# A change to a kernel

A Trainium2 kernel in raw Bass. Each change is traced through the code before it is run; then its result is given, and at the end why.

## The inputs

From the reference program:

~~~python
D_MODEL = 1024
BATCH = 1
SEQ = 1024
DEPTH = 2
GRID_W = 64
CTX_LEN = 256
N_MIXERS = 4
EPS = 1e-6
ROPE_THETA = 10000.0
BLOCK = 128
N_FOURIER_GROUPS = 4
FOURIER_GROUP = D_MODEL // N_FOURIER_GROUPS
CONV_WIDTH = 3
MLA_HEADS = 16
MLA_Q_RANK = 256
MLA_KV_RANK = 128
MLA_NOPE = 128
MLA_ROPE = 64
MLA_V = 128
MLA_SCALE = (MLA_NOPE + MLA_ROPE) ** -0.5
GQA_Q_HEADS = 16
GQA_KV_HEADS = 4
GQA_GROUP = GQA_Q_HEADS // GQA_KV_HEADS
GQA_HEAD_DIM = 64
GQA_SCALE = GQA_HEAD_DIM ** -0.5
WINDOW = 128
N_EXPERTS = 16
N_EXPERT_GROUPS = 4
EXPERTS_PER_GROUP = N_EXPERTS // N_EXPERT_GROUPS
TOP_K = 2
EXPERT_FF = 256
N_FOURIER_LAYERS = (DEPTH + 3) // N_MIXERS
N_CONV_LAYERS = (DEPTH + 2) // N_MIXERS
N_MLA_LAYERS = (DEPTH + 1) // N_MIXERS
N_GQA_LAYERS = DEPTH // N_MIXERS
kernel_name = "hybrid_interleaved_diffusion_backbone"
~~~

The reference program's inputs, by name, type and shape:

~~~text
x: float32 [1, 1024, 1024]
c: float32 [1, 1024]
ctx: float32 [1, 256, 1024]
c_ctx: float32 [1024]
w_ada: float32 [2, 1024, 6144]
b_ada: float32 [2, 6144]
norm_mix: float32 [2, 1024]
norm_ffn: float32 [2, 1024]
fourier_w_out: float32 [1, 1024, 1024]
conv_w_in: float32 [1, 1024, 3072]
conv_w: float32 [1, 3, 1024]
conv_w_out: float32 [1, 1024, 1024]
mla_w_in: float32 [0, 1024, 448]
mla_q_norm: float32 [0, 256]
mla_kv_norm: float32 [0, 128]
mla_w_uq: float32 [0, 256, 3072]
mla_w_ukv: float32 [0, 128, 4096]
mla_q_gain: float32 [0, 192]
mla_k_gain: float32 [0, 192]
mla_w_out: float32 [0, 2048, 1024]
gqa_w_in: float32 [0, 1024, 1536]
gqa_q_gain: float32 [0, 64]
gqa_k_gain: float32 [0, 64]
gqa_sink: float32 [0, 16]
gqa_w_out: float32 [0, 1024, 1024]
router_w: float32 [1024, 16]
router_bias: float32 [16]
moe_w_gate: float32 [2, 16, 1024, 256]
moe_w_up: float32 [2, 16, 1024, 256]
moe_w_down: float32 [2, 16, 256, 1024]
~~~

## The kernel

This version passes the check below. Parts that the changes do not touch are left out, as marked.

~~~python
import numpy as np
from contextlib import ExitStack
import concourse.bass as bass
from concourse import mybir
P = 128
SEQ, D = 1024, 1024
NT = SEQ // P
NC = D // P
BANK = 512
GROUPS, GROUP = 4, 256
EXPERTS, EGROUPS, PER_GROUP, TOP = 16, 4, 4, 2
FF = 256
PAIRS = SEQ * TOP
MAX_SLOTS = (PAIRS + EXPERTS * (P - 1)) // P
ADA = 6 * D
ADA_ROWS = 2
ADA_BLOCK = D * ADA_ROWS // (D // P)
# ... lines 18 to 40 left out
def shape_constants():
# ... lines 42 to 48 left out
    e = np.arange(EXPERTS)
    t[:, C_TRI:C_TRI + EXPERTS ** 2] = (e[None, :] < e[:, None]).reshape(-1)
    t[:, C_STEP:C_STEP + NT] = P * np.arange(NT)
    t[:, C_STEP] = -1
    for m, (first, step) in enumerate(TILES):
# ... lines 54 to 58 left out
def backbone(nc, x, c, w_ada, b_ada, norm_mix, norm_ffn, fourier_w_out, conv_w_in, conv_w, conv_w_out,
# ... lines 60 to 63 left out
    ds = bass.ds
    def sem(name):
        return top.enter_context(nc.semaphore(name))
# ... lines 67 to 74 left out
        def put(self, name, shape, dt=f32):
            t = nc.alloc_sbuf_tensor_at(name, shape, dt, offset=self.at)
            self.at += (width(shape) + 31) // 32 * 32
            return t
# ... lines 79 to 82 left out
    X = keep.put("X", [P, NT, D])
    XS = [keep.put(f"XS{i}", [P, D]) for i in range(2)]
    ROWS = keep.put("ROWS", [P, 4, D])
# ... lines 86 to 88 left out
    RW = keep.put("RW", [P, NC, EXPERTS])
    RB = keep.put("RB", [P, EXPERTS])
# ... lines 91 to 101 left out
    SEID = keep.put("SEID", [P, MAX_SLOTS + 1], i32)
    POSI = keep.put("POSI", [P, TOP, NT], u32)
    ENDI = keep.put("ENDI", [P, EXPERTS], i32)
    SQ = keep.put("SQ", [P, D])
    ada_at = keep.at
    ACC = keep.put("ACC", [P, ADA])
    WA = [keep.put(f"WA{i}", [P, ADA_ROWS, D]) for i in range(2)]
# ... lines 109 to 112 left out
    FAB = r.put("FAB", [P, 2, D])
    FAA = r.put("FAA", [P, 2, D])
    r = Region(fourier_at)
    XN = r.put("XN", [P, NT, D])
    fold_at = r.at
    FB = r.put("FB", [P, 4, D])
    fa_at = r.at
    FA = r.put("FA", [P, 4, D])
    tables_at = r.at
    TB = r.put("TB", [P, N_TABLE])
    ef_at = r.at
    EF = [r.put(f"EF{i}", [P, 2, 2, N_FREQ]) for i in range(2)]
    assert r.at <= base + width(arena.shape) - 32, (r.at - base, width(arena.shape))
    r = Region(fa_at)
    FAAB = r.put("FAAB", [P, D])
    FAAA = r.put("FAAA", [P, D])
    WAE = Region(ef_at).put("WAE", [P, 2, ADA_ROWS, D])
    FT = Region(fourier_at).put("FT", [P, NC, SEQ])
    WF = Region(fold_at).put("WF", [P, NC, D])
    VS = Region(ada_at - width(SQ.shape)).put("VS", [P, 2, N_FOLD])
    ST = Region(ada_at - width(SQ.shape)).put("ST", [EXPERTS, SEQ])
    r = Region(phase)
    RAW = r.put("RAW", [P, 2, 2, NC, FF])
    scratch_at = r.at
    WH = [r.put(f"WH{i}", [P, 2, NC, FF], f32r) for i in range(2)]
    WL = [r.put(f"WL{i}", [P, 2, NC, FF], f32r) for i in range(2)]
    XTL = r.put("XTL", [P, NC, P], f32r)
    SG = r.put("SG", [P, FF])
    assert r.at <= base + width(arena.shape) - 32, (r.at - base, width(arena.shape))
    r = Region(base)
    WDR = r.put("WDR", [P, 2, FF // P, D])
# ... lines 144 to 156 stand in the diff
    H = [r.put(f"H{i}", [P, D]) for i in range(4)]
    HTM = [r.put(f"HTM{i}", [P, NC, P]) for i in range(2)]
    r = Region(scratch_at + 2 * width(WH[0].shape))
    SMALL = r.put("SMALL", [P, 24, NT, EXPERTS])
    TINY = r.put("TINY", [P, 24, 40])
    ROWHOT = r.put("ROWHOT", [P, TOP * NT, P])
    SLOTHOT = r.put("SLOTHOT", [P, TOP * NT, 2, MAX_SLOTS])
    assert r.at <= base + width(arena.shape) - 32, (r.at - base, width(arena.shape))
    r = Region(phase)
    HTH = r.put("HTH", [P, NC, SEQ], f32r)
    HTL = r.put("HTL", [P, NC, SEQ], f32r)
    zt_at = r.at
    ZT = r.put("ZT", [P, NC, SEQ])
    u_at = r.at
    U = r.put("U", [P, SEQ + 2])
    assert r.at <= base + width(arena.shape) - 32, (r.at - base, width(arena.shape))
    NF = Region(u_at).put("NF", [P, D])
    rows_at = base + width(X.shape) + 2 * width(XS[0].shape)
    r = Region(rows_at)
    WINL = [r.put(f"WINL{i}", [P, NC, P], f32r) for i in range(2)]
    WINH = [r.put(f"WINH{i}", [P, NC, P], f32r) for i in range(2)]
    r = Region(rows_at)
    WINR = [r.put(f"WINR{i}", [P, NC, P]) for i in range(2)]
    r = Region(ada_at - width(SQ.shape))
    CB = [r.put(f"CB{i}", [P, BANK]) for i in range(2)]
# ... lines 182 to 185 left out
    XN2 = Region(zt_at).put("XN2", [P, NT, D])
    WOR = Region(phase).put("WOR", [P, NC, D])
    r = Region(phase)
    WOL, WOH = r.put("WOL", [P, NC, D], f32r), r.put("WOH", [P, NC, D], f32r)
    r = Region(ada_at + width(ACC.shape))
    ZH = [r.put(f"ZH{i}", [P, NC, P], f32r) for i in range(2)]
    ZL = [r.put(f"ZL{i}", [P, NC, P], f32r) for i in range(2)]
    PS = top.enter_context(nc.psum_tensor("PS", [P, 8, BANK], f32))
    def bank(i, n=1):
        return PS[:, i:i + n, :].rearrange("p b n -> p (b n)")
    h_dram = [nc.dram_tensor(f"h_dram{i}", [SEQ, D], f32, kind="Internal").ap() for i in range(2)]
    x_dram = [nc.dram_tensor(f"x_dram{i}", [SEQ + P, D], f32, kind="Internal").ap() for i in range(2)]
    consts_in, small_in, c_in, tables_in = sem("consts_in"), sem("small_in"), sem("c_in"), sem("tables_in")
    vectors_in, vectors_tr, warm = sem("vectors_in"), sem("vectors_tr"), sem("warm")
    bias_in, norm_row_in, out_done = (
        sem(n) for n in ("bias_in", "norm_row_in", "out_done"))
    wf_in = [sem(f"wf_in{i}") for i in range(GROUPS)]
    wout_in = [sem(f"wout_in{i}") for i in range(4)]
    x_in = [sem(f"x_in{i}") for i in range(4)]
    res_in = [sem(f"res_in{i}") for i in range(NT)]
    wa_in = [sem(f"wa_in{i}") for i in range(4)]
    win_in = [sem(f"win_in{i}") for i in range(2)]
    h_stored = [sem(f"h_stored{i}") for i in range(4)]
    gathered = [[sem(f"gathered{layer}_{i}") for i in range(2)] for layer in range(2)]
# ... lines 210 to 216 stand in the diff
    (y_added, moe_done, scores_T, pt_scaled, rs_ready, scaled, acc_clear, wa_used, silu_c, sq_done, var_ready, sd_ready, folds, cols_mm, cols_ready, step1_mm, pt_act,
     pt_dve, ef_ready, step2_mm, vs_ready, ft_act, ft_dve, rows_mm, row_evac, y_mm, x_ready, h_ready, h_tr,
     hT_ready, router_mm, scores_tr, mask_ready, rank_mm, hot_ready, table_mm, routed, xt_tr, xt_act, xt_dve,
     gu_mm, silu_g, he_ready, he_tr, yd_mm, yo_ready, xn2_ready, conv_tr, hT_act,
     win_free, wout_high, wout_low, z_high, z_low, win_high, win_low, hT_high, hT_dve, cin_mm, cb_ready, bb_ready, u_ready, z_ready, u_zero) = (
        sem(n) for n in ("y_added moe_done scores_T pt_scaled rs_ready scaled acc_clear wa_used silu_c sq_done var_ready sd_ready folds cols_mm cols_ready step1_mm "
                         "pt_act pt_dve ef_ready step2_mm vs_ready ft_act ft_dve rows_mm row_evac y_mm x_ready "
                         "h_ready h_tr hT_ready router_mm scores_tr mask_ready rank_mm hot_ready table_mm routed "
                         "xt_tr xt_act xt_dve gu_mm silu_g he_ready he_tr yd_mm yo_ready "
                         "xn2_ready conv_tr hT_act win_free wout_high wout_low z_high z_low win_high win_low hT_high hT_dve cin_mm cb_ready bb_ready u_ready z_ready u_zero").split())
    odd_mm, pt_odd_done = sem("odd_mm"), sem("pt_odd_done")
    act_step, dve_step = sem("act_step"), sem("dve_step")
    block = top.enter_context(nc.Block())
    ODD_BANKS = (0, 1, 4, 5)
    PAIR_LOOPS = (MAX_SLOTS - 3) // 2
    PARTS = (1, 2, 0)
    NORMS = ((0, 1, 2, 3), (4, 5), (6,), (7,))
    ADA_MIXER = 2 * D // ADA_BLOCK
    ADA_EARLY = ADA_MIXER // 4
    ADA_LOADS = ADA_EARLY + (N_ADA - ADA_MIXER) // 2
    WA_ALL = [WA[0][:], WA[1][:], WAE[:, 0], WAE[:, 1]]
    ALWAYS = PAIRS // P // 2
    PIECES = 4
    HALF = EXPERTS // 2
    def piece_of(t, i):
        return t[:, :, 2 * i:2 * i + 2, :].rearrange("p j c f -> p j (c f)")
    def down_part(e, f):
        return WDR[:, ds(e & 1, 1), f, :].rearrange("p r n -> p (r n)")
    def raw_piece(e, i):
        return RAW[:, ds(e & 1, 1), :, 2 * i:2 * i + 2, :].rearrange("p r j c f -> p (r j) (c f)")
# ... lines 247 to 250 left out
    def load_ada(sp, layer, piece, pair, par):
        src = w_ada[layer].rearrange("(p k) n -> p k n", k=NC)[:, ADA_ROWS * pair:ADA_ROWS * (pair + 1), ds(piece * D, D)]
# ... lines 253 to 255 left out
    def rows_of(t, layer, m):
        first, step = (m * P, 1) if layer else TILES[m]
        return t[ds(first, P, step=step), :]
# ... lines 259 to 261 left out
    def slots_used(engine):
        return engine.value_load(SEID[0:1, MAX_SLOTS:MAX_SLOTS + 1], min_val=PAIRS // P, max_val=MAX_SLOTS)
    @block.sync
    def _(sp):
# ... lines 266 to 283 left out
        sp.sem_inc(raw_in[1], 32)
        sp.sem_inc(down_in[1], 16)
        def end_of(e):
            return sp.value_load(ENDI[0:1, ds(e, 1)], min_val=1, max_val=MAX_SLOTS)
        def load_gate_up(layer, e, par):
            for j, w in enumerate((moe_w_gate, moe_w_up)):
                src = w[layer].rearrange("e d f -> (e d) f")[ds(e * D, D), :].rearrange("(p c) f -> p c f", p=P)
                sp.dma_start(RAW[:, par, j], src).then_inc(raw_in[par], 16)
        def load_down(layer, e, par):
            src = moe_w_down[layer].rearrange("e f d -> (e f) d")[ds(e * FF, FF), :].rearrange("(f p) d -> p f d", p=P)
            sp.dma_start(WDR[:, par], src).then_inc(down_in[par], 16)
        for layer in range(2):
# ... lines 296 to 307 left out
            def after_down(e):
                sp.wait_ge(yd_mm, end_of(e) + b)
# ... lines 310 to 322 left out
            after_down(EXPERTS - 3)
            load_down(layer, EXPERTS - 1, 1)
            if layer == 0:
                def load_win(j, part, par):
                    src = conv_w_in[0].rearrange("(c p) (s n) -> p c s n", p=P, s=3)[:, :, part, ds(j * P, P)]
# ... lines 328 to 343 left out
                with sp.Fori(1, NC // 2) as i:
                    for k in range(2):
                        for n in range(3):
                            sp.wait_ge(cin_mm, 6 * i + (3 * k + n - 1))
                            sp.sem_inc(win_free, 1)
# ... lines 349 to 362 left out
    def _(pool):
# ... lines 364 to 376 left out
        def scatter(layer, s):
            pool.wait_ge(yo_ready, s + (layer * MAX_SLOTS + 1))
            if s:
                pool.wait_ge(y_scattered[layer], 16 * s)
                pool.sem_inc(y_added, 1)
# ... lines 382 to 389 left out
        for layer in range(2):
# ... lines 391 to 405 left out
            for i in range(PAIR_LOOPS):
# ... lines 407 to 413 left out
                with pool.Else():
                    pool.wait_ge(y_added, 2 * i + (layer * MAX_SLOTS - 1))
                    pool.sem_inc(y_added, 2)
# ... lines 417 to 420 left out
            with pool.Else():
                pool.wait_ge(y_scattered[layer], (used + (used & 1)) * 16)
                pool.sem_inc(y_added, MAX_SLOTS - 2 * PAIR_LOOPS)
            pool.sem_inc(y_added, 1)
            pool.sem_inc(moe_done, 1)
    @block.scalar
    def _(act):
# ... lines 428 to 455 left out
        for t in range(4, NT):
            nc.scalar.activation(XN[:, t, :], XN[:, t, :], ACT.Copy, scale=RS[:, t:t + 1]).then_inc(scaled, 1)
        def pt_odd(dt):
            act.wait_ge(odd_mm, dt + 1)
            nc.scalar.activation(PT[:, dt, :, 0:256], bank(ODD_BANKS[dt % 4]).rearrange("p (s n) -> p s n", s=2),
                                 ACT.Copy).then_inc(pt_odd_done, 1)
        def pt_evac(dt):
            act.wait_ge(step1_mm, dt + 1)
            nc.scalar.activation(PT[:, dt, :, 512:640], bank(3)[:, 0:256].rearrange("p (s n) -> p s n", s=2),
                                 ACT.Copy).then_inc(pt_act, 1)
        def pt_scale(g):
            act.wait_ge(pt_dve, 2 * g + 1)
            nc.scalar.activation(PT[:, 2 * g], PT[:, 2 * g], ACT.Copy,
                                 scale=AC[:, 1, 2 * g:2 * g + 1]).then_inc(pt_scaled, 1)
        def mix_evac(ch):
# ... lines 471 to 474 left out
            nc.scalar.activation(VS[:, ch % 2, :], bank(b + 1)[:, 0:N_FOLD], ACT.Copy).then_inc(vs_ready, 1)
            nc.scalar.activation(FT[:, ch, 768:1024].rearrange("p (b n) -> p b n", b=2), PS[:, b:b + 2, N_FOLD:BANK],
                                 ACT.Copy).then_inc(ft_act, 1)
# ... lines 478 to 499 left out
        for m, (first, step) in enumerate(TILES):
            act.dma_start(X[:, m, :], x_rows[ds(first, P, step=step), :]).then_inc(res_in[m], 16)
        def row_evac_act(n, row, b):
            act.wait_ge(rows_mm, n)
            nc.scalar.activation(row, bank(b, 2), ACT.Copy).then_inc(row_evac, 1)
        row_evac_act(1, G1, 6)
        def tile_high(m):
            if m >= 2:
                act.wait_ge(y_mm, NT + m - 1)
            nc.scalar.activation(ZH[m % 2][:], tile_of(ZT, m), ACT.Copy).then_inc(z_high, 1)
        for layer in range(2):
# ... lines 511 to 515 left out
            def transposed(m):
# ... lines 517 to 519 left out
                nc.scalar.activation(HTM[m % 2][:].rearrange("p c n -> p (c n)"), bank(4, 2),
                                     ACT.Copy).then_inc(hT_ready, 1)
# ... lines 522 to 538 left out
            square_of(6)
            for m in range(2, 6):
                transposed(m)
            root(NORMS[2])
            transposed(6)
            square_of(7)
            root(NORMS[3])
            transposed(7)
            for half in range(2):
                act.wait_ge(router_mm, layer * NT + 4 * half + 4)
                nc.scalar.activation(ST[:, half * BANK:(half + 1) * BANK], bank(6 + half)[0:EXPERTS, :],
                                     ACT.Sigmoid).then_inc(scores_T, 1)
            b = layer * MAX_SLOTS
            def xt_high(s):
                act.wait_ge(xt_tr, s + (b + 1))
                nc.scalar.activation(XTH[:].rearrange("p c n -> p (c n)"), bank(0, 2),
                                     ACT.Copy).then_inc(xt_act, 1)
            def weights_high(s, par, pieces=range(PIECES)):
                e = act.value_load(SEID[0:1, ds(s, 1)], min_val=0, max_val=EXPERTS - 1)
                if 0 in pieces:
                    act.wait_ge(raw_in[0], even_loaded(e, layer, 32))
                    act.wait_ge(raw_in[1], odd_loaded(e, layer, 32))
                for i in pieces:
                    nc.scalar.activation(piece_of(WH[par], i), raw_piece(e, i), ACT.Copy).then_inc(w_high, 1)
# ... lines 563 to 574 stand in the diff
                nc.scalar.activation(SG[:], bank(2)[:, 0:FF], ACT.Silu).then_inc(silu_g, 1)
            def slot(s, par):
                down_high(s - 1)
                weights_high(s + 1, 1 - par, (2, 3))
                gate(s)
                xt_high(s + 1)
                weights_high(s + 2, par, (0, 1))
            def load_ada_block(q, k):
                act.wait_ge(wa_used, 4 * q + (N_ADA + k - 1))
                load_ada(act, 1, q, k, k % 2)
            act.wait_ge(routed, layer + 1)
            used = slots_used(act)
            weights_high(0, 0)
            weights_high(1, 1)
            xt_high(0)
            act.wait_ge(gu_mm, b + 1)
            if layer:
                act.wait_ge(he_ready, b)
            nc.scalar.activation(SG[:], bank(2)[:, 0:FF], ACT.Silu).then_inc(silu_g, 1)
            xt_high(1)
            weights_high(2, 0, (0, 1))
            if layer == 0:
                with act.Fori(0, ADA_MIXER // 4) as q:
                    for k in range(4):
                        slot(4 * q + (1 + k), 1 - k % 2)
                        load_ada_block(q, k)
            with act.Fori(0 if layer else ADA_MIXER // 2, ALWAYS) as i:
                for k in range(2):
                    slot(2 * i + (1 + k), 1 - k)
            with act.Fori(ALWAYS, PAIR_LOOPS) as i:
                with act.If(used > 2 * i):
                    for k in range(2):
# ... lines 607 to 616 stand in the diff
                gate(MAX_SLOTS - 2)
                xt_high(MAX_SLOTS - 1)
                down_high(MAX_SLOTS - 2)
                gate(MAX_SLOTS - 1)
                down_high(MAX_SLOTS - 1)
            with act.Else():
                act.wait_ge(w_high, 2 * PIECES * PAIR_LOOPS + ((b + 3) * PIECES - 2))
                act.sem_inc(silu_g, 2)
# ... lines 625 to 631 stand in the diff
                        act.wait_ge(x_back[m], 16)
                        squares(X[:, m, :], m)
                    root(tiles)
                def high(n, par, loads, used):
                    if used is not None:
                        act.wait_ge(cin_mm, used)
                    act.wait_ge(win_in[par], loads * 16)
                    nc.scalar.activation(WINH[par][:], WINR[par][:], ACT.Copy).then_inc(win_high, 1)
                high(0, 0, 1, None)
                high(1, 1, 1, None)
                for ch in range(NC):
                    act.wait_ge(conv_tr, ch + 1)
                    if ch >= 2:
                        act.wait_ge(hT_dve, ch - 1)
                    nc.scalar.activation(HTF[ch % 2][:], bank(6 - 2 * (ch % 2), 2), ACT.Identity,
                                         scale=AC[:, 1, ch:ch + 1], bias=AC[:, 0, ch:ch + 1]).then_inc(hT_act, 1)
                def c_gate(j):
                    act.wait_ge(cin_mm, 3 * j + 1)
                    act.wait_ge(u_ready, 2 * j)
                    for half in range(2):
                        nc.scalar.activation(CB[half][:], bank(3 * half), ACT.Copy).then_inc(cb_ready, 1)
                def b_gate(j, read):
                    act.wait_ge(cin_mm, 3 * j + 3)
                    if read is not None:
                        act.wait_ge(z_ready, read)
                    for half in range(2):
                        nc.scalar.activation(BB[:, half * BANK:(half + 1) * BANK], bank(3 * half + 2),
                                             ACT.Copy).then_inc(bb_ready, 1)
                act.wait_ge(cin_mm, 1)
                for half in range(2):
                    nc.scalar.activation(CB[half][:], bank(3 * half), ACT.Copy).then_inc(cb_ready, 1)
# ... lines 663 to 686 left out
                for q in range(4):
                    act.wait_ge(wout_in[q], 16)
                    nc.scalar.activation(WOH[:, 2 * q:2 * q + 2, :], WOR[:, 2 * q:2 * q + 2, :],
                                         ACT.Copy).then_inc(wout_high, 1)
    @block.vector
    def _(dve):
        V = nc.vector
# ... lines 694 to 699 left out
        def rstd(tiles=range(NT)):
# ... lines 701 to 705 left out
            V.tensor_scalar(var, SS[:, cols], 1.0 / D, EPS, ALU.mult, ALU.add).then_inc(var_ready, 1)
# ... lines 707 to 714 left out
        for t in range(4):
            dve.wait_ge(scaled, t + 1)
            V.scalar_tensor_tensor(out=FB[:, t, :], in0=XN[:, t, :], scalar=RS[:, t:t + 1], in1=XN[:, t + 4, :],
                                   op0=ALU.mult, op1=ALU.subtract).then_inc(folds, 1)
# ... lines 719 to 722 left out
        V.tensor_tensor(FAB[:], FA[:, 0:2, :], FA[:, 2:4, :], ALU.subtract).then_inc(folds, 1)
        link(V.tensor_tensor(FAA[:], FA[:, 0:2, :], FA[:, 2:4, :], ALU.add))
        dve.wait_ge(folds, 5)
        V.tensor_tensor(FAAB[:], FAA[:, 0, :], FAA[:, 1, :], ALU.subtract).then_inc(folds, 1)
        V.tensor_tensor(FAAA[:], FAA[:, 0, :], FAA[:, 1, :], ALU.add).then_inc(folds, 1)
        def ada_block(layer, piece, pair, par, loads, step_at):
            dst = ACC[:, ds(piece * D, D)]
# ... lines 730 to 765 left out
        link(V.scalar_tensor_tensor(out=AC[:, 1, :], in0=bank(6)[:, NC:2 * NC], scalar=1.0, in1=NM[:, 0, :],
                                    op0=ALU.add, op1=ALU.mult))
# ... lines 768 to 771 left out
        link(V.tensor_tensor(SHS[:, 1, :], pairs[:, 0], pairs[:, 1], ALU.subtract))
# ... lines 773 to 785 left out
        def mix_evac(ch):
# ... lines 787 to 789 left out
            V.tensor_tensor(FT[:, ch, 0:256], u[:, 0:256], v[:, 0:256], ALU.subtract)
            V.tensor_tensor(FT[:, ch, 512:640], u[:, 256:384], v[:, 256:384], ALU.subtract)
# ... lines 792 to 817 left out
        def tile_low(m):
            dve.wait_ge(z_high, m + 1)
            V.tensor_tensor(ZL[m % 2][:], tile_of(ZT, m), ZH[m % 2][:].bitcast(f32), ALU.subtract).then_inc(z_low, 1)
        for layer in range(2):
# ... lines 822 to 892 left out
            link(V.tensor_tensor(biased, scores, RB[:, None, :].to_broadcast([P, NT, EXPERTS]), ALU.add))
# ... lines 894 to 919 left out
            for i, mk in enumerate((m1, m2)):
# ... lines 921 to 933 left out
            counts = tiny(12, EXPERTS)
            link(V.tensor_tensor(counts, before[:, NT - 1, :], total[:, NT - 1, :], ALU.add))
            over = t3(15).rearrange("p m e -> p (m e)").rearrange("p (e j) -> p e j", j=NT)
            link(V.tensor_tensor(over, counts[:, :, None].to_broadcast([P, EXPERTS, NT]),
                                 K[:, None, C_STEP:C_STEP + NT].to_broadcast([P, EXPERTS, NT]), ALU.is_gt))
            n_slots, start, end = tiny(13, EXPERTS), tiny(14, EXPERTS), tiny(15, EXPERTS)
            link(V.tensor_reduce(n_slots, over, X_AXIS, ALU.add))
            lower_e = SMALL[:, 16:18].rearrange("p a m e -> p (a m e)").rearrange("p (e k) -> p e k", k=EXPERTS)
            link(V.tensor_tensor(lower_e, n_slots[:, None, :].to_broadcast([P, EXPERTS, EXPERTS]),
                                 K[:, C_TRI:C_TRI + EXPERTS ** 2].rearrange("p (e k) -> p e k", k=EXPERTS), ALU.mult))
            link(V.tensor_reduce(start, lower_e, X_AXIS, ALU.add))
            link(V.tensor_tensor(end, start, n_slots, ALU.add))
            ended = SMALL[:, 18:23].rearrange("p a m e -> p (a m e)")[:, 0:MAX_SLOTS * EXPERTS].rearrange(
                "p (s e) -> p s e", e=EXPERTS)
            link(V.tensor_tensor(ended, end[:, None, :].to_broadcast([P, MAX_SLOTS, EXPERTS]),
                                 K[:, C_SLOT:C_SLOT + MAX_SLOTS][:, :, None].to_broadcast([P, MAX_SLOTS, EXPERTS]),
                                 ALU.is_le))
            link(V.tensor_reduce(tiny(16, MAX_SLOTS), ended, X_AXIS, ALU.add))
            link(V.tensor_scalar(SEID[:, 0:MAX_SLOTS], tiny(16, MAX_SLOTS), float(EXPERTS - 1), None, ALU.min))
            link(V.tensor_copy(SEID[:, MAX_SLOTS:MAX_SLOTS + 1], end[:, EXPERTS - 1:EXPERTS]))
# ... lines 954 to 956 left out
            link(V.tensor_tensor(posn, posn, start[:, None, :].to_broadcast([P, NT, EXPERTS]), ALU.add))
            for i, mk in enumerate((m1, m2)):
# ... lines 959 to 965 left out
            link(V.tensor_scalar(ROWI, POS, P - 1, None, ALU.bitwise_and))
            slot_f, row_f = tiny(20, TOP * NT), tiny(21, TOP * NT)
            link(V.tensor_copy(slot_f, SLOTI))
            link(V.tensor_copy(row_f, ROWI))
            A = TOP * NT
            V.tensor_tensor(ROWHOT[:], row_f[:, :, None].to_broadcast([P, A, P]),
                            K[:, None, C_ROW:C_ROW + P].to_broadcast([P, A, P]), ALU.is_equal).then_inc(hot_ready, 1)
            link(V.tensor_tensor(SLOTHOT[:, :, 1, :], slot_f[:, :, None].to_broadcast([P, A, MAX_SLOTS]),
                                 K[:, None, C_SLOT:C_SLOT + MAX_SLOTS].to_broadcast([P, A, MAX_SLOTS]), ALU.is_equal))
            for i in range(TOP):
                V.tensor_tensor(SLOTHOT[:, i * NT:(i + 1) * NT, 0, :], SLOTHOT[:, i * NT:(i + 1) * NT, 1, :],
                                K[:, C_TOKEN + n0:C_TOKEN + n0 + NT][:, :, None].to_broadcast([P, NT, MAX_SLOTS]),
                                ALU.mult).then_inc(hot_ready, 1)
            dve.wait_ge(hot_ready, 5 * layer + 3)
            for i in range(TOP):
                V.tensor_tensor(SLOTHOT[:, i * NT:(i + 1) * NT, 1, :], SLOTHOT[:, i * NT:(i + 1) * NT, 1, :],
                                tiny(8 + i, NT)[:, :, None].to_broadcast([P, NT, MAX_SLOTS]),
                                ALU.mult).then_inc(hot_ready, 1)
            dve.wait_ge(table_mm, layer + 1)
            spare = tiny(22, MAX_SLOTS)
            link(V.tensor_scalar(spare, bank(5)[:, 0:MAX_SLOTS], 0.0, K[:, C_SPARE:C_SPARE + 1], ALU.is_equal, ALU.mult))
            link(V.scalar_tensor_tensor(out=TOKI[:], in0=bank(5)[:, 0:MAX_SLOTS], scalar=-1.0, in1=spare,
                                        op0=ALU.add, op1=ALU.add))
# ... lines 989 to 1002 stand in the diff
            def xt_low(s):
                dve.wait_ge(xt_act, s + (b + 1))
                V.tensor_tensor(XTL[:].rearrange("p c n -> p (c n)"), bank(0, 2),
                                XTH[:].rearrange("p c n -> p (c n)").bitcast(f32),
                                ALU.subtract).then_inc(xt_dve, 1)
            def weights_low(s, par, e, pieces=range(PIECES)):
                for i in pieces:
                    dve.wait_ge(w_high, s * PIECES + (b * PIECES + i + 1))
                    V.tensor_tensor(piece_of(WL[par], i), raw_piece(e, i), piece_of(WH[par], i).bitcast(f32),
                                    ALU.subtract).then_inc(w_low, 1)
            def expert_of(s):
                return dve.value_load(SEID[0:1, ds(s, 1)], min_val=0, max_val=EXPERTS - 1)
            def weights_of(s, par):
                weights_low(s, par, expert_of(s))
            def y_evac(s, par, free=True):
                dve.wait_ge(yd_mm, s + (b + 1))
                if free:
                    dve.wait_ge(y_added, s + (b - 1))
                V.scalar_tensor_tensor(out=YO[par][:], in0=bank(4, 2), scalar=WOF[:, ds(s, 1)], in1=G2,
                                       op0=ALU.mult, op1=ALU.mult).then_inc(yo_ready, 1)
            def body(s, par, free=True):
                e0, e1, e2 = expert_of(s - 1), expert_of(s + 1), expert_of(s + 2)
                het_split(s - 1)
                down_low(s - 1, e0)
                weights_low(s + 1, 1 - par, e1, (2, 3))
                gated(s, par)
                xt_low(s + 1)
                weights_low(s + 2, par, e2, (0, 1))
                y_evac(s - 1, 1 - par, free)
            def pair_slot(i, k):
                body(2 * i + (1 + k), 1 - k)
            weights_of(0, 0)
            xt_low(0)
            weights_of(1, 1)
            gated(0, 0)
            xt_low(1)
            weights_low(2, 0, expert_of(2), (0, 1))
            for s in (1, 2):
                body(s, s % 2, free=False)
            used = slots_used(dve)
            if layer == 0:
                dve.wait_ge(bias_in, 32)
            def ada_of(piece, k):
                if layer == 0:
                    ada_block(1, piece, k, k % 2, 2 * piece + (k // 2 + 1 + ADA_LOADS),
                              4 * piece + (k + count[0]))
            def pair_if_used(i):
                with dve.If(used > 2 * i):
                    for k in range(2):
# ... lines 1052 to 1058 stand in the diff
                with dve.Fori(0, ADA_MIXER // 4) as q:
                    for k in range(4):
                        ada_of(q, k)
                        pair_slot(2 * q + (1 + k // 2), k % 2)
                count[0] += ADA_MIXER * (ADA_ROWS - 1)
            with dve.Fori(1 if layer else ADA_MIXER // 2 + 1, ALWAYS) as i:
                for k in range(2):
                    pair_slot(i, k)
            with dve.Fori(ALWAYS, PAIR_LOOPS) as i:
                pair_if_used(i)
            with dve.If(used > 2 * PAIR_LOOPS):
                for s in (MAX_SLOTS - 2, MAX_SLOTS - 1, MAX_SLOTS):
                    e0 = expert_of(s - 1)
                    het_split(s - 1)
                    down_low(s - 1, e0)
                    if s + 1 < MAX_SLOTS:
                        weights_low(s + 1, 1 - s % 2, expert_of(s + 1), (2, 3))
                    if s < MAX_SLOTS:
                        gated(s, s % 2)
                    if s + 1 < MAX_SLOTS:
                        xt_low(s + 1)
# ... lines 1080 to 1086 stand in the diff
                dve.sem_inc(xt_dve, 1)
                dve.sem_inc(yo_ready, 3)
            if layer == 0:
                dve.wait_ge(cols_mm, 2)
                link(V.tensor_copy(AC[:, 0, :], bank(6)[:, 0:NC]))
                V.scalar_tensor_tensor(out=AC[:, 1, :], in0=bank(6)[:, NC:2 * NC], scalar=1.0, in1=NM[:, 1, :],
                                       op0=ALU.add, op1=ALU.mult).then_inc(cols_ready, 1)
                dve.wait_ge(cols_ready, 2)
            if layer == 0:
                for tiles in NORMS:
                    rstd(tiles)
                    for m in tiles:
                        dve.wait_ge(x_back[m], 16)
                        V.tensor_scalar(XN2[:, m, :], X[:, m, :], RS[:, m:m + 1], None, ALU.mult).then_inc(xn2_ready, 1)
                def low(n, par):
                    dve.wait_ge(win_high, n + 1)
                    V.tensor_tensor(WINL[par][:], WINR[par][:], WINH[par][:].bitcast(f32),
                                    ALU.subtract).then_inc(win_low, 1)
                low(0, 0)
                for ch in range(NC):
                    dve.wait_ge(hT_act, ch + 1)
                    V.tensor_copy(HTH[:, ch, :], HTF[ch % 2][:]).then_inc(hT_high, 1)
                    dve.wait_ge(hT_high, ch + 1)
                    V.tensor_tensor(HTL[:, ch, :], HTF[ch % 2][:], HTH[:, ch, :].bitcast(f32),
                                    ALU.subtract).then_inc(hT_dve, 1)
# ... lines 1112 to 1116 left out
                def taps(j):
                    dve.wait_ge(cin_mm, 3 * j + 2)
                    for half in range(2):
                        dve.wait_ge(cb_ready, 2 * j + (half + 1))
                        V.tensor_tensor(U[:, 1 + half * BANK:1 + (half + 1) * BANK], CB[half][:],
# ... lines 1122 to 1124 left out
                    V.tensor_scalar(Z[:], U[:, 1:SEQ + 1], CW[:, 1, ds(j, 1)], None, ALU.mult).then_inc(dve_step, 1)
                    dve.wait_ge(dve_step, at + 1)
                    V.scalar_tensor_tensor(out=Z[:], in0=U[:, 0:SEQ], scalar=CW[:, 0, ds(j, 1)], in1=Z[:],
                                           op0=ALU.mult, op1=ALU.add).then_inc(dve_step, 1)
                    dve.wait_ge(dve_step, at + 2)
                    V.scalar_tensor_tensor(out=Z[:], in0=U[:, 2:SEQ + 2], scalar=CW[:, 2, ds(j, 1)], in1=Z[:],
                                           op0=ALU.mult, op1=ALU.add).then_inc(dve_step, 1)
                def gate(j, piece, half):
# ... lines 1133 to 1135 left out
                    V.tensor_tensor(ZT[:, ds(j, 1), :].rearrange("p a n -> p (a n)"), Z[:], BB[:],
# ... lines 1137 to 1161 left out
                for q in range(4):
                    dve.wait_ge(wout_high, q + 1)
                    V.tensor_tensor(WOL[:, 2 * q:2 * q + 2, :], WOR[:, 2 * q:2 * q + 2, :],
                                    WOH[:, 2 * q:2 * q + 2, :].bitcast(f32), ALU.subtract).then_inc(wout_low, 1)
    @block.tensor
    def _(pe):
        T = nc.tensor
        def columns():
            for j in range(2 * NC):
                ins = T.matmul(bank(6)[:, j:j + 1], ACC[:, j * P:(j + 1) * P], ones[:, 0:1], start=True, stop=True)
            ins.then_inc(cols_mm, 1)
        def row(piece, b):
            for h in range(2):
                ins = T.matmul(bank(b + h), ones, ACC[:, piece * D + h * BANK:piece * D + (h + 1) * BANK],
                               start=True, stop=True)
            ins.then_inc(rows_mm, 1)
        def step1_odd(dt):
# ... lines 1179 to 1181 left out
            for t in range(4):
                if dt == 0:
                    pe.wait_ge(folds, t + 1)
                ins = T.matmul(bank(ODD_BANKS[dt % 4]), FB[:, t, cs], TB[:, t * 512:(t + 1) * 512],
                               start=t == 0, stop=t == 3)
            ins.then_inc(odd_mm, 1)
        def step1(dt):
# ... lines 1189 to 1192 left out
            for t in range(2):
                T.matmul(bank(2)[:, 0:256], FAB[:, t, cs], TB[:, 2048 + t * 256:2304 + t * 256],
                         start=t == 0, stop=t == 1)
            pe.wait_ge(folds, 7)
            T.matmul(bank(2)[:, 256:512], FAAB[:, cs], TB[:, 2560:2816], start=True, stop=True)
            if dt >= 1:
                pe.wait_ge(pt_act, dt)
            T.matmul(bank(3)[:, 0:256], FAAA[:, cs], TB[:, 2816:3072], start=True, stop=True).then_inc(step1_mm, 1)
        def step2(g):
            pe.wait_ge(ef_ready, g + 1)
            for r in range(2):
# ... lines 1204 to 1210 left out
                T.matmul(bank(b)[:, 0:N_FOLD], cos, e[:, 0, 0:N_FOLD], start=True, stop=True)
                for i in range(2):
                    at = N_FOLD + i * P
                    T.matmul(bank(b + i)[:, N_FOLD:BANK], cos, e[:, 0, at:at + P], start=True, stop=False)
                    T.matmul(bank(b + i)[:, N_FOLD:BANK], msin, e[:, 1, at:at + P], start=False, stop=True)
                T.matmul(bank(b + 1)[:, 0:N_FOLD], sin, e[:, 1, 0:N_FOLD], start=True, stop=True).then_inc(step2_mm, 1)
# ... lines 1217 to 1221 left out
        T.transpose(bank(7)[:, 0:5 * NC], VECR[:], ident[0:5 * NC, 0:5 * NC]).then_inc(vectors_tr, 1)
# ... lines 1223 to 1233 left out
        def fourier_out(m):
# ... lines 1235 to 1237 left out
            for ch in range(NC):
                if m == 0 and ch % 2 == 0:
                    pe.wait_ge(wf_in[ch // 2], 16)
                for h in range(2):
                    ins = T.matmul(bank(b + h), FT[:, ch, m * P:(m + 1) * P], WF[:, ch, h * BANK:(h + 1) * BANK],
                                   start=ch == 0, stop=ch == NC - 1)
            ins.then_inc(y_mm, 1)
            if m == 0:
                pe.wait_ge(wa_used, ADA_MIXER + D // ADA_BLOCK)
# ... lines 1247 to 1255 left out
        def conv_out(m):
# ... lines 1257 to 1260 left out
            for ch in range(NC):
                if m == 0 and ch % 2 == 0:
                    pe.wait_ge(wout_low, ch // 2 + 1)
                for i, (z, w) in enumerate(((ZH, WOH), (ZH, WOL), (ZL, WOH))):
                    for h in range(2):
                        ins = T.matmul(bank(b + h), z[m % 2][:, ch, :], w[:, ch, h * BANK:(h + 1) * BANK],
                                       start=ch == 0 and i == 0, stop=ch == NC - 1 and i == 2)
            ins.then_inc(y_mm, 1)
        for layer in range(2):
            n0, b0 = layer * NT, layer * MAX_SLOTS
            mixer_out = conv_out if layer else fourier_out
            def router(m):
                pe.wait_ge(small_in, 32)
                pe.wait_ge(hT_ready, n0 + m + 1)
                for ch in range(NC):
                    ins = T.matmul(bank(6, 2)[0:EXPERTS, m * P:(m + 1) * P], RW[:, ch, :], HTM[m % 2][:, ch, :],
                                   start=ch == 0, stop=ch == NC - 1)
                ins.then_inc(router_mm, 1)
            def hidden_transposed(m):
# ... lines 1280 to 1284 left out
                for ch in range(NC):
                    ins = T.transpose(bank(4, 2)[:, ch * P:(ch + 1) * P], H[m % 4][:, ch * P:(ch + 1) * P], ident)
# ... lines 1287 to 1299 left out
            for half in range(2):
                pe.wait_ge(scores_T, 2 * layer + half + 1)
                for m in range(4 * half, 4 * half + 4):
                    ins = T.transpose(bank(4)[:, m * EXPERTS:(m + 1) * EXPERTS], ST[:, m * P:(m + 1) * P],
                                      ident[0:EXPERTS, 0:EXPERTS])
            ins.then_inc(scores_tr, 1)
            both = SMALL[:, 9].rearrange("p m e -> p (m e)")
            pe.wait_ge(mask_ready, layer + 1)
            T.matmul(bank(0)[:, 0:P], lower, both, start=True, stop=True)
            T.matmul(bank(0)[:, P:2 * P], ones, both, start=True, stop=True).then_inc(rank_mm, 1)
            pe.wait_ge(hot_ready, 5 * (layer + 1))
            for a in range(TOP * NT):
                ins = T.matmul(bank(5)[:, 0:2 * MAX_SLOTS], ROWHOT[:, a, :], SLOTHOT[:, a].rearrange("p k s -> p (k s)"),
                               start=a == 0, stop=a == TOP * NT - 1)
            ins.then_inc(table_mm, 1)
            def transposes(s, par, nth):
                pe.wait_ge(gathered[layer][par], nth * 16)
                for ch in range(NC):
                    ins = T.transpose(bank(0, 2)[:, ch * P:(ch + 1) * P], XG[par][:, ch * P:(ch + 1) * P], ident)
                ins.then_inc(xt_tr, 1)
            def gate_up(s, par):
                pe.wait_ge(xt_act, s + (b0 + 1))
                pe.wait_ge(xt_dve, s + (b0 + 1))
                for ch in range(NC):
                    if ch % 2 == 0:
                        pe.wait_ge(w_low, s * PIECES + (b0 * PIECES + ch // 2 + 1))
                    for i, (x, w) in enumerate(((XTH, WH), (XTH, WL), (XTL, WH))):
                        ins = T.matmul(bank(2), x[:, ch, :], w[par][:, :, ch, :],
                                       start=ch == 0 and i == 0, stop=ch == NC - 1 and i == 2)
                ins.then_inc(gu_mm, 1)
            def hidden_transposes(s, par):
# ... lines 1331 to 1348 stand in the diff
                    gate_up(s, par)
# ... lines 1350 to 1365 stand in the diff
                slot(2 * i + 2, 0, i + 2)
            used = slots_used(pe)
            with pe.Fori(ALWAYS, PAIR_LOOPS) as i:
                with pe.If(used > 2 * i):
                    slot(2 * i + 1, 1, i + 2)
                    slot(2 * i + 2, 0, i + 2)
                with pe.Else():
                    pe.wait_ge(yd_mm, 2 * i + b0)
                    for sig in (xt_tr, gu_mm, he_tr, yd_mm):
                        pe.sem_inc(sig, 2)
            n = PAIR_LOOPS
            with pe.If(used > 2 * n):
                slot(MAX_SLOTS - 2, 1, n + 2)
                slot(MAX_SLOTS - 1, 0, 0, more=False)
                slot(MAX_SLOTS, 1, 0, more=False, last=True)
            with pe.Else():
                pe.wait_ge(yd_mm, 2 * n + b0)
                pe.sem_inc(xt_tr, 1)
                pe.sem_inc(gu_mm, 2)
                pe.sem_inc(he_tr, 3)
                pe.sem_inc(yd_mm, 3)
            if layer == 0:
                pe.wait_ge(wa_used, N_ADA + ADA_MIXER)
# ... lines 1389 to 1391 left out
                def conv_transposes(ch):
                    if ch >= 2:
                        pe.wait_ge(hT_act, ch - 1)
                    for m in range(NT):
                        ins = T.transpose(bank(6 - 2 * (ch % 2), 2)[:, m * P:(m + 1) * P],
# ... lines 1397 to 1400 left out
                def cin(n, par, idx, read):
# ... lines 1402 to 1404 left out
                    for ch in range(NC):
                        if isinstance(n, int) and n == 0:
                            pe.wait_ge(hT_dve, ch + 1)
                        for half in range(2):
                            b, cols = 3 * half + idx, slice(half * BANK, (half + 1) * BANK)
                            T.matmul(bank(b), WINH[par][:, ch, :], HTH[:, ch, cols], start=ch == 0, stop=False)
                            T.matmul(bank(b), WINH[par][:, ch, :], HTL[:, ch, cols], start=False, stop=False)
                        for half in range(2):
                            b, cols = 3 * half + idx, slice(half * BANK, (half + 1) * BANK)
                            ins = T.matmul(bank(b), WINL[par][:, ch, :], HTH[:, ch, cols], start=False,
# ... lines 1415 to 1437 left out
def kernel(**inputs):
# ... lines 1439 to 1449 left out
    out = nc.dram_tensor("out_0_dram", (1, SEQ, D), _mybir.dt.float32, kind="ExternalOutput").ap()
# ... lines 1451 to 1453 left out
~~~

## The check

Each version is built for the chip and then run in the instruction-level simulator with its race detector on. The run must end, and the outputs must be finite and agree with the reference within bounds. A version can fail by a data race, a semaphore race, a deadlock, NaN or inf, wrong values, a read of memory that it has not written, or a refusal by the build. The simulator fills memory that was never written with NaN and refuses most reads of bytes that still belong to an earlier tile.

## Change 1, to the kernel above

~~~diff
--- before.py
+++ after.py
@@ -144,13 +144,14 @@
     XG = [r.put(f"XG{i}", [P, D]) for i in range(2)]
     YO = [r.put(f"YO{i}", [P, D]) for i in range(2)]
     XTH = r.put("XTH", [P, NC, P], f32r)
-    WDH = r.put("WDH", [P, FF // P, D], f32r)
-    WDL = r.put("WDL", [P, FF // P, D], f32r)
+    WDH = r.put("WDH", [P, D], f32r)
+    WDL = r.put("WDL", [P, D], f32r)
     assert r.at <= base + width(X.shape) + 2 * width(XS[0].shape) + 3 * D * 4
     r = Region(ada_at - width(SQ.shape))
     HE = [r.put(f"HE{i}", [P, FF]) for i in range(2)]
-    HETH = r.put("HETH", [P, FF // P, P], f32r)
-    HETL = r.put("HETL", [P, FF // P, P], f32r)
+    HETH = r.put("HETH", [P, P], f32r)
+    HETL = r.put("HETL", [P, P], f32r)
+    HETF = r.put("HETF", [P, P])
     assert r.at <= ada_at
     NF0 = Region(tables_at).put("NF0", [P, D])
     r = Region(ada_at)
@@ -210,7 +211,7 @@
     raw_in = [sem(f"raw_in{i}") for i in range(2)]
     down_in = [sem(f"down_in{i}") for i in range(2)]
     w_high, w_low, het_high, het_low = sem("w_high"), sem("w_low"), sem("het_high"), sem("het_low")
-    wd_high, wd_low = sem("wd_high"), [sem(f"wd_low{f}") for f in range(FF // P)]
+    wd_high, wd_low, het_full = sem("wd_high"), sem("wd_low"), sem("het_full")
     x_stored = [sem(f"x_stored{i}") for i in range(2)]
     y_scattered = [sem(f"y_scattered{i}") for i in range(2)]
     x_back = [sem(f"x_back{i}") for i in range(NT)]
@@ -563,12 +564,12 @@
             def down_high(s):
                 e = act.value_load(SEID[0:1, ds(s, 1)], min_val=0, max_val=EXPERTS - 1)
                 act.wait_ge(he_tr, s + (b + 1))
-                nc.scalar.activation(HETH[:].rearrange("p f n -> p (f n)"), bank(3)[:, 0:FF], ACT.Copy).then_inc(het_high, 1)
-                act.wait_ge(yd_mm, s + b)
                 act.wait_ge(down_in[0], even_loaded(e, layer, 16))
                 act.wait_ge(down_in[1], odd_loaded(e, layer, 16))
-                for f in range(FF // P):
-                    nc.scalar.activation(WDH[:, f], down_part(e, f), ACT.Copy).then_inc(wd_high, 1)
+                nc.scalar.activation(HETF[:], bank(3)[:, P:2 * P], ACT.Copy).then_inc(het_full, 1)
+                nc.scalar.activation(HETH[:], bank(3)[:, 0:P], ACT.Copy).then_inc(het_high, 1)
+                act.wait_ge(yd_mm, s + b)
+                nc.scalar.activation(WDH[:], down_part(e, 0), ACT.Copy).then_inc(wd_high, 1)
             def gate(s):
                 act.wait_ge(gu_mm, s + (b + 1))
                 act.wait_ge(he_ready, s + b)
@@ -607,10 +608,10 @@
                         slot(2 * i + (1 + k), 1 - k)
                 with act.Else():
                     act.wait_ge(w_high, 2 * PIECES * i + ((b + 3) * PIECES - 2))
-                    for sig in (silu_g, xt_act, het_high):
+                    for sig in (silu_g, xt_act, het_high, het_full):
                         act.sem_inc(sig, 2)
                     act.sem_inc(w_high, 2 * PIECES)
-                    act.sem_inc(wd_high, 2 * (FF // P))
+                    act.sem_inc(wd_high, 2)
             with act.If(used > 2 * PAIR_LOOPS):
                 down_high(MAX_SLOTS - 3)
                 weights_high(MAX_SLOTS - 1, 0, (2, 3))
@@ -625,7 +626,8 @@
                 act.sem_inc(xt_act, 1)
                 act.sem_inc(w_high, 2)
                 act.sem_inc(het_high, 3)
-                act.sem_inc(wd_high, 3 * (FF // P))
+                act.sem_inc(wd_high, 3)
+                act.sem_inc(het_full, 3)
             if layer == 0:
                 for tiles in NORMS:
                     for m in tiles:
@@ -989,14 +991,12 @@
             V.tensor_copy(WOF[:], bank(5)[:, MAX_SLOTS:2 * MAX_SLOTS]).then_inc(routed, 1)
             b = layer * MAX_SLOTS
             def het_split(s):
+                dve.wait_ge(het_full, s + (b + 1))
                 dve.wait_ge(het_high, s + (b + 1))
-                V.tensor_tensor(HETL[:].rearrange("p f n -> p (f n)"), bank(3)[:, 0:FF],
-                                HETH[:].rearrange("p f n -> p (f n)").bitcast(f32), ALU.subtract).then_inc(het_low, 1)
+                V.tensor_tensor(HETL[:], bank(3)[:, 0:P], HETH[:].bitcast(f32), ALU.subtract).then_inc(het_low, 1)
             def down_low(s, e):
-                for f in range(FF // P):
-                    dve.wait_ge(wd_high, s * (FF // P) + (b * (FF // P) + f + 1))
-                    V.tensor_tensor(WDL[:, f], down_part(e, f), WDH[:, f].bitcast(f32),
-                                    ALU.subtract).then_inc(wd_low[f], 1)
+                dve.wait_ge(wd_high, s + (b + 1))
+                V.tensor_tensor(WDL[:], down_part(e, 0), WDH[:].bitcast(f32), ALU.subtract).then_inc(wd_low, 1)
             def gated(s, par):
                 dve.wait_ge(silu_g, s + (b + 1))
                 V.tensor_tensor(HE[par][:], SG[:], bank(2)[:, FF:2 * FF], ALU.mult).then_inc(he_ready, 1)
@@ -1052,7 +1052,7 @@
                         pair_slot(i, k)
                 with dve.Else():
                     dve.wait_ge(yo_ready, 2 * i + b)
-                    for sig in (het_low, he_ready, xt_dve, yo_ready, *wd_low):
+                    for sig in (het_low, he_ready, xt_dve, yo_ready, wd_low):
                         dve.sem_inc(sig, 2)
                     dve.sem_inc(w_low, 2 * PIECES)
             if layer == 0:
@@ -1080,7 +1080,7 @@
                     y_evac(s - 1, 1 - s % 2)
             with dve.Else():
                 dve.wait_ge(yo_ready, 2 * PAIR_LOOPS + b)
-                for sig in (het_low, *wd_low):
+                for sig in (het_low, wd_low):
                     dve.sem_inc(sig, 3)
                 dve.sem_inc(w_low, 2)
                 dve.sem_inc(he_ready, 2)
@@ -1331,18 +1331,22 @@
                 for f in range(FF // P):
                     ins = T.transpose(bank(3)[:, f * P:(f + 1) * P], HE[par][:, f * P:(f + 1) * P], ident)
                 ins.then_inc(he_tr, 1)
-            def down(s):
+            def down(s, e):
+                pe.wait_ge(het_full, s + (b0 + 1))
+                W = WDR[:, ds(e & 1, 1), 1, :].rearrange("p r n -> p (r n)")
+                for h in range(2):
+                    T.matmul(bank(4 + h), HETF[:], W[:, h * BANK:(h + 1) * BANK], start=True, stop=False)
                 pe.wait_ge(het_high, s + (b0 + 1))
                 pe.wait_ge(het_low, s + (b0 + 1))
-                last = FF // P - 1
-                for f in range(FF // P):
-                    pe.wait_ge(wd_low[f], s + (b0 + 1))
-                    for i, (x, w) in enumerate(((HETH, WDH), (HETH, WDL), (HETL, WDH))):
-                        for h in range(2):
-                            ins = T.matmul(bank(4 + h), x[:, f, :], w[:, f, h * BANK:(h + 1) * BANK],
-                                           start=f == 0 and i == 0, stop=f == last and i == 2)
+                pe.wait_ge(wd_low, s + (b0 + 1))
+                for i, (x, w) in enumerate(((HETH, WDH), (HETH, WDL), (HETL, WDH))):
+                    for h in range(2):
+                        ins = T.matmul(bank(4 + h), x[:], w[:, h * BANK:(h + 1) * BANK], start=False, stop=i == 2)
                 ins.then_inc(yd_mm, 1)
+            def expert_of(s):
+                return pe.value_load(SEID[0:1, ds(s, 1)], min_val=0, max_val=EXPERTS - 1)
             def slot(s, par, next_nth, more=True, last=False):
+                e = expert_of(s - 1)
                 pe.wait_ge(he_ready, s + b0)
                 hidden_transposes(s - 1, 1 - par)
                 if not last:
@@ -1350,16 +1354,17 @@
                 if more:
                     transposes(s + 1, 1 - par, next_nth)
                 pe.wait_ge(yo_ready, s + (b0 - 1))
-                down(s - 1)
+                down(s - 1, e)
             pe.wait_ge(routed, layer + 1)
             transposes(0, 0, 1)
             gate_up(0, 0)
             transposes(1, 1, 1)
+            e = expert_of(0)
             pe.wait_ge(he_ready, 1 + b0)
             hidden_transposes(0, 0)
             gate_up(1, 1)
             transposes(2, 0, 2)
-            down(0)
+            down(0, e)
             slot(2, 0, 2)
             with pe.Fori(1, ALWAYS) as i:
                 slot(2 * i + 1, 1, i + 2)
~~~

### Trace

1. Hunks in diff order.
- Layout: WDH and WDL shrink from [P, 2, D] to [P, D]. HETH and HETL shrink to [P, P]. HETF [P, P] in f32 is new, in the SQ region.
- Semaphores: `wd_low` becomes one semaphore and `het_full` is new.
- ACT `down_high`: the down_in waits move up. HETF copies bank(3) cols 128:256, HETH copies cols 0:128, and WDH takes only f=0.
- ACT Else branches: het_full gets 2 and 3, wd_high gets 2 and 3.
- DVE `het_split` and `down_low`: half 0 only, with an added het_full wait.
- DVE Else branches: wd_low gets 2 and 3.
- PE `down(s, e)`: half 1 becomes a direct fp32 matmul of HETF by WDR[e&1, 1], then three f32r products for half 0. `expert_of` is new on PE, and both callers pass e.

2. Space. The second region starts at ada_at - 4096. HE0 and HE1 take 2 × 1024 = 2048 bytes; HETH, HETL and HETF take 512 each, so the end is 3584. `assert r.at <= ada_at` holds with 512 bytes left. The first region shrinks by 8192 bytes, and WDH and WDL are last in it, so no other buffer moves. The semaphore total is unchanged: wd_high plus two wd_low before, wd_high, wd_low and het_full now.

3. Does anything else live on HETF's bytes (3072 to 3584) while it is used? SQ, ST, VS and CB share them. ST is written by the sigmoid and read by PE transposes before `scores_tr`, which precede `routed`. HETF is first written after `act.wait_ge(routed, layer + 1)`. After the experts, the squares run only after `x_back[m]`. The left-out lines that issue those DMAs are not visible. Before the change HETL held these bytes until the same yd_mm increments, so HETF's lifetime asks for no later guard than HETL's did.

4. Half indexing. `load_down` uses "(f p) d -> p f d", so WDR[:, par, 1] holds ff rows 128 to 255. The transposes put HE cols 128:256 in bank(3) cols 128:256, which is HETF. Contraction over partitions pairs HETF[p] with row 128+p. Half 0 pairs HETH and HETL with WDH and WDL from f=0. Both halves are summed once each.

5. PSUM flags. For h=0 and h=1 the fp32 matmul opens banks 4 and 5 with start=True. Each bank then gets three matmuls with start=False, stop at i==2. One group per bank is open at a time. The PSUM page's `has_written` rule makes the first overwrite and the others add. No other matmul touches banks 4 and 5 between.

6. Is bank 4 or 5 still being read when the earlier start=True fires? In slot(s), `pe.wait_ge(yo_ready, s + (b0 - 1))` comes first; for s=2, b0=0 it wants 1, so slot 0 has been evacuated. For down(0), the DVE reads of bank(5) into TOKI and WOF, and of bank(4) scores, precede the `routed` increment PE waited for. Inside `down` only het_full is awaited before the opening matmuls, and with the yo_ready and routed waits ahead of it that is enough for the output banks.

7. Is the raw weight in WDR before PE reads it? ACT waits down_in[0] and down_in[1] for e, then copies HETF and increments het_full. PE waits `het_full >= s + b0 + 1`. Slot 0 needs 1, slot 5 needs 6, slot 30 needs 31, and layer 1 slot 0 needs 32. The DMA wait sits before the increment on ACT's queue, so the order carries over. Moving the down_in waits up is what makes this hold.

8. Can SP reload WDR under the PE read? `after_down(e)` waits yd_mm >= end + b. yd_mm is on the last matmul of down; the TensorE page states that matmuls complete in program order, so the two fp32 reads are finished too. If used is odd, say 21, slot 21 also runs with expert min(16, 15) = 15, parity 1. ACT and DVE also read parity 1 for that slot in the old code. Its later guard goes through `y_scattered` with `used + (used & 1)` = 22, then `moe_done`, both downstream of that slot's yd_mm. The first load lines of the next layer are left out.

9. Does the earlier down_in wait close a cycle? The load for e needs yd_mm >= end(e-2) + b, at most s + b for a slot s of e. PE reaches s through down(s-1), which needs HETF and WDH of s-1, not of s. ACT previously reached these same waits after yd_mm; only HETH of s is delayed, and the waits for wd_high and wd_low that follow it on DVE and PE already stood behind down_in. No cycle appears.

10. HETF overwrite. ACT writes HETF for s after he_tr s+b+1. PE order is hidden_transposes(0), gate_up(1), transposes(2), down(0), slot(2) with hidden_transposes(1). So he_tr for s follows down(s-1) on PE, and the old HETF and HETH reads are complete. HETL is written after het_high, so the same chain covers it. WDH still waits `yd_mm >= s + b`. WDL follows wd_high.

11. Bank 3 between ACT and DVE. A first look at only het_high would leave the HETF read in doubt, but DVE waits both het_full and het_high before reading bank(3) cols 0:128. Both ACT reads are finished. The next PE write to bank 3 comes after down waited het_full, het_high and het_low. No two engines meet in that bank.

12. Counts. MAX_SLOTS = 4080 // 128 = 31, PAIR_LOOPS = 14. ACT: slots 1 to 28 call down_high(0..27), and the final If adds 28, 29, 30: 31 each of het_full, het_high and wd_high. Skipped pairs add 2 and the final Else adds 3 to each. DVE `down_low` waits wd_high s+b+1: slot 0 wants 1, slot 30 wants 31. wd_low gets 1 per slot, 2 or 3 when skipped. ACT's Else first waits on w_high, whose last increment is the last activation of the preceding slot, so earlier het_full increments have landed. Only ACT raises het_full, so a wait cannot be met by a different engine.

13. New PE register read. `expert_of(0)` follows the routed wait, after linked SEID writes. slot(s) loads SEID[s-1]: slot(31) reads index 30 of 32 columns. Values lie in 0..15. Layer 1's SEID writes come after DVE has consumed scores transposed by PE later than every layer 0 load. PE already loads from SEID in slots_used, and ACT and DVE slice WDR by `ds(e & 1, 1)`.

14. Operand legality. HETF and W are both f32, K=128, M=128, N=512, output one bank, contiguous. fp32 matmuls of width 512 already stand in step1_odd. The moving operand has a register offset; the Trainium skill does not say this is refused for fp32. Offset and size are element aligned, and W stays in its row of 4096 bytes. The f32r operands are written as f32r by ACT and DVE. Precision of half 1 is full fp32.

15. Weighing. No hunk yields a fault. The riskiest new access is PE's direct read of WDR half 1, closed before by the down_in waits ahead of `.then_inc(het_full, 1)` and after by `sp.wait_ge(yd_mm, end_of(e) + b)`. Residual doubt is the register-addressed fp32 moving operand and left-out load lines. The forecast is that the version will pass.

Verdict before the run: it passes the check (chance of passing: 88 in 100).

### Result

The version passed the check. It also gave the right result on a Trainium2 chip.

## Why change 1 passed

A near version failed with a data race:

~~~text
PsumBankConflict: PSUM bank conflict (core 0): DVE READ(PS) and the earlier Activation READ(PS) both use PSUM bank 3, partitions 0-31, and nothing orders them: the earlier instruction is Activation instruction #106 and engine DVE is only synchronized with Activation instructions through #105.
Prior Instruction I-1902 : ACT Activation out=[dt.float32@HETF_112_set:[[128, 128], [1, 128]]] in=[dt.float32@PS_set+1664:[[4096, 128], [1, 128]], 0, 1, 0] func=ActivationFunctionType.Copy  update:S[het_full]++1
[cut]
~~~

From that version to this one:

~~~diff
--- before.py
+++ after.py
@@ -565,9 +565,9 @@
                 e = act.value_load(SEID[0:1, ds(s, 1)], min_val=0, max_val=EXPERTS - 1)
                 act.wait_ge(he_tr, s + (b + 1))
-                nc.scalar.activation(HETH[:], bank(3)[:, 0:P], ACT.Copy).then_inc(het_high, 1)
-                nc.scalar.activation(HETF[:], bank(3)[:, P:2 * P], ACT.Copy).then_inc(het_full, 1)
-                act.wait_ge(yd_mm, s + b)
                 act.wait_ge(down_in[0], even_loaded(e, layer, 16))
                 act.wait_ge(down_in[1], odd_loaded(e, layer, 16))
+                nc.scalar.activation(HETF[:], bank(3)[:, P:2 * P], ACT.Copy).then_inc(het_full, 1)
+                nc.scalar.activation(HETH[:], bank(3)[:, 0:P], ACT.Copy).then_inc(het_high, 1)
+                act.wait_ge(yd_mm, s + b)
                 nc.scalar.activation(WDH[:], down_part(e, 0), ACT.Copy).then_inc(wd_high, 1)
             def gate(s):
@@ -992,4 +992,5 @@
             b = layer * MAX_SLOTS
             def het_split(s):
+                dve.wait_ge(het_full, s + (b + 1))
                 dve.wait_ge(het_high, s + (b + 1))
                 V.tensor_tensor(HETL[:], bank(3)[:, 0:P], HETH[:].bitcast(f32), ALU.subtract).then_inc(het_low, 1)
~~~

The easiest place to break is PSUM bank 3. ACT reads it twice in `down_high`: `bank(3)[:, P:2 * P]` into HETF and `bank(3)[:, 0:P]` into HETH. DVE then reads `bank(3)[:, 0:P]` in `het_split`.

The Trainium skill's PSUM page gives the rule: two engines may not touch one bank and quadrant at once, even for two reads of disjoint columns.

The near version issued the HETH copy first, and `het_split` waited for `het_high` alone. The message names the pair. The ACT read at PS+1664 is bank 3 (3 × 512 = 1536) plus column 128, the HETF copy, #106. DVE was synchronized only through #105, likely the HETH copy issued just before it.

Here DVE first executes `dve.wait_ge(het_full, s + (b + 1))`, and then the `het_high` wait. The HETF copy now also stands before the HETH copy that raises `het_high`. By the message's count, the later copy's signal would likely cover both; either edit alone was not run.

PE's direct read of WDR half 1 holds too: both `down_in` waits precede the `het_full` increment that `down` awaits, and SP reloads only after `yd_mm`.

The trace in hindsight. One detail in step 3 is false: VS does not share HETF's bytes. `PS[:, b:b + 2, N_FOLD:BANK]` fills the 256 columns 768:1024, so N_FOLD is 384, and VS takes 2 × 384 × 4 = 3072 bytes from the region's start and ends where HETF begins. The slip is harmless. Step 11 decided it: DVE waits for both ACT signals before reading bank 3, the very conflict that the near version hit. Recounts agree: 4080 // 128 = 31 slots, 14 pair loops, 28 + 3 = 31 increments of `het_full`, and 3584 of 4096 bytes in the second region. The pass settles the doubt in step 14 on the fp32 moving operand at a register offset, for the build and simulator; the separate chip result shows it working there. Steps 3 and 8 leaned partly on left-out lines, the `x_back` DMAs and the next layer's first loads. The pass shows no fault there in this run.

To carry over. When one PSUM read on an engine is split into two copies with separate semaphores, check that another engine's access to that bank waits for both copies, even if it uses only one copy's columns.
